# A change to a kernel

A Trainium2 kernel in raw Bass. Each change is traced through the code before it is run; then its result is given, and at the end why.

## The inputs

From the reference program:

~~~python
D_MODEL = 1024
BATCH = 1
SEQ = 1024
DEPTH = 1
DEC_BATCH = 8
DEC_SEQ = 8
PAST_LEN = 1024
PAGE_SIZE = 128
N_HEADS = 8
QK_NOPE = 64
QK_ROPE = 32
V_HEAD = 64
Q_RANK = 384
KV_RANK = 256
MLA_WIDTH = N_HEADS * V_HEAD
QK_SCALE = (QK_NOPE + QK_ROPE) ** -0.5
ROPE_BASE = 10000.0
Q_BLOCK = 128
N_GROUPS = 8
GROUP_DIM = 64
GMLP_WIDTH = N_GROUPS * GROUP_DIM
CHUNK = 128
OFF_KV = Q_RANK
OFF_KR = OFF_KV + KV_RANK
OFF_G = OFF_KR + QK_ROPE
IN_COLS = OFF_G + 2 * GMLP_WIDTH
MIX_WIDTH = MLA_WIDTH + GMLP_WIDTH
D_FF = -(-8 * D_MODEL // (3 * 256)) * 256
EPS = 1e-6
kernel_name = "hymba_mla_gmlp_decoder_step"
_drawn_inputs = setup_inputs
def setup_inputs(seed: int = 0) -> dict:
    key = jax.random.key(seed)
    ks = iter(jax.random.split(key, 32))
    f32 = jnp.float32
    def nrm(shape, scale):
        return jax.random.normal(next(ks), shape, f32) * scale
    def gain(shape):
        return 1.0 + 0.05 * jax.random.normal(next(ks), shape, f32)
    n_pages = PAST_LEN // PAGE_SIZE
    n_used = DEC_BATCH * n_pages
    n_pool = n_used + (n_used + 3) // 4
    page_table = jax.random.permutation(next(ks), n_pool)[:n_used].reshape(DEC_BATCH, n_pages).astype(jnp.int32)
    return {
        "x_prompt": nrm((BATCH, SEQ, D_MODEL), 1.0),
        "x_sample": nrm((DEC_BATCH, DEC_SEQ, D_MODEL), 1.0),
        "cache_ckv": nrm((DEPTH, n_pool, PAGE_SIZE, KV_RANK), 1.0),
        "cache_krope": nrm((DEPTH, n_pool, PAGE_SIZE, QK_ROPE), 1.0),
        "page_table": page_table,
        "norm1_g": gain((DEPTH, D_MODEL)),
        "w_in": nrm((DEPTH, D_MODEL, IN_COLS), D_MODEL ** -0.5),
        "q_norm_g": gain((DEPTH, Q_RANK)),
        "w_q_up": nrm((DEPTH, Q_RANK, N_HEADS * (QK_NOPE + QK_ROPE)), Q_RANK ** -0.5),
        "kv_norm_g": gain((DEPTH, KV_RANK)),
        "w_uk": nrm((DEPTH, KV_RANK, N_HEADS, QK_NOPE), KV_RANK ** -0.5),
        "w_uv": nrm((DEPTH, KV_RANK, N_HEADS, V_HEAD), KV_RANK ** -0.5),
        "v_norm_g": gain((DEPTH, GMLP_WIDTH)),
        "v_norm_b": nrm((DEPTH, GMLP_WIDTH), 0.02),
        "w_spatial": nrm((DEPTH, N_GROUPS, CHUNK, CHUNK), CHUNK ** -0.5),
        "b_spatial": 1.0 + nrm((DEPTH, N_GROUPS, CHUNK), 0.1),
        "out_norm_mla_g": gain((DEPTH, MLA_WIDTH)),
        "out_norm_gmlp_g": gain((DEPTH, GMLP_WIDTH)),
        "w_out": nrm((DEPTH, MIX_WIDTH, D_MODEL), MIX_WIDTH ** -0.5),
        "norm2_g": gain((DEPTH, D_MODEL)),
        "w_gate": nrm((DEPTH, D_MODEL, D_FF), D_MODEL ** -0.5),
        "w_up": nrm((DEPTH, D_MODEL, D_FF), D_MODEL ** -0.5),
        "w_down": nrm((DEPTH, D_FF, D_MODEL), D_FF ** -0.5),
        "final_norm_g": gain((D_MODEL,)),
    }
def setup_inputs(seed=0):
    import zlib
    import numpy as np
    out = dict(_drawn_inputs(seed))
    spreads = {}
    factors = {'v_norm_b': 2.873}
    for name, (base, spread) in spreads.items():
        noise = np.random.default_rng([zlib.crc32(name.encode()), seed]).standard_normal(out[name].shape)
        drawn = base * np.exp(spread * noise) if base else spread * noise
        out[name] = __import__('jax').numpy.asarray(drawn.astype(out[name].dtype))
    for name, factor in factors.items():
        out[name] = (out[name] * factor).astype(out[name].dtype)
    return out
~~~

## The kernel

This version passes the check below. Parts that the changes do not touch are left out, as marked.

~~~python
from contextlib import ExitStack
import concourse.bass as bass
from concourse import mybir
F32 = mybir.dt.float32
F32R = mybir.dt.float32r
I32 = mybir.dt.int32
ALU = mybir.AluOpType
ACT = mybir.ActivationFunctionType
AX = mybir.AxisListType
P = 128
D = 1024
SEQ = 1024
NB, TS = 8, 8
NS = NB * TS
T = SEQ + NS
KD = D // P
H = 8
NOPE, ROPE, VH = 64, 32, 64
QK = NOPE + ROPE
QR, KVR = 384, 256
KQ, KC = QR // P, KVR // P
G, GD = 8, 64
GW = G * GD
KG = GW // P
FF = 2816
NF = FF // P
PAGES, PAGE, POOL = 8, 128, 80
EPS = 1e-6
SCALE = QK ** -0.5
CH = [(0, 384), (384, 384), (768, 320)]
NC = len(CH)
CH1 = [(0, 128), (128, 256), (384, 384), (768, 320)]
J_N1 = 0
J_N2 = J_N1 + len(CH1)
J_N3 = J_N2 + 2 * NC
J_N4 = J_N3 + NC
J_N5 = J_N4 + NC
NT = 9
# ... lines 39 to 45 stand in the diff
N_HEAD = N_IN + KQ + KC + 1
N_OUT = N_HEAD + 2 * PAIRS
N_FF = N_OUT + KD
MIXED = [*range(KG, 2 * KG), *range(KG)]
U_SPLITS, U_LOWS = (3, 4, 5, 6), (4, 5, 6, 7)
SUM_LAG = 3
BODY = 6
def rows(t):
# ... lines 54 to 69 left out
def build(nc, d):
    ctx = ExitStack()
    with ctx:
        class Region:
            def __init__(self, start, end=None):
                self.start, self.here, self.end = start, start, end
            def put(self, name, shape, dt=F32):
                n = 4
                for s in shape[1:]:
                    n *= s
                t = nc.alloc_sbuf_tensor_at(name, shape, dt, offset=self.here)
                self.here += (n + 31) // 32 * 32
                assert self.end is None or self.here <= self.end, name
                return t
        small = Region((nc.sbuf_base + 63) // 64 * 64)
        ident = small.put("ident", [P, P])
# ... lines 86 to 94 stand in the diff
        vgb = Region(rope0).put("vgb", [P, 2, GW])
        g1, gq, gkv = small.put("g1", [P, KD]), small.put("gq", [P, KQ]), small.put("gkv", [P, KC])
        g_mla, g_gmlp = small.put("g_mla", [P, KG]), small.put("g_gmlp", [P, KG])
        g2, gf = small.put("g2", [P, KD]), small.put("gf", [P, KD])
        bs, bs8 = small.put("bs", [P, G]), small.put("bs8", [NS, G])
        pages = small.put("pages", [1, NB * PAGES], I32)
        mhalf = small.put("mhalf", [P, 1])
        stat6, mv = small.put("stat6", [P, 2, 6]), small.put("mv", [P, 2, 2])
        sums = small.put("sums", [P, 3])
        ms, rt = small.put("ms", [P, 4, 3]), small.put("rt", [P, 4, 3])
        ve, rv, ssq = (small.put(n, [P, 4]) for n in ("ve", "rv", "ssq"))
        mx, nmx, sm, rsm = (small.put(n, [P, 4]) for n in ("mx", "nmx", "sm", "rsm"))
        A0 = (small.here + 63) // 64 * 64
        B0 = A0 + 8 * T * KD + 1024
        C0 = B0 + 8 * T * KD
        W0 = C0 + 4 * T * KD + 1024
# ... lines 111 to 113 left out
        reg = Region(W0, R0)
# ... lines 115 to 117 left out
        reg = Region(W0, R0)
# ... lines 119 to 122 left out
        reg = Region(A0, B0)
        hH, hL = reg.put("hH", [P, KD, T], F32R), reg.put("hL", [P, KD, T], F32R)
        reg = Region(B0, C0)
# ... lines 126 to 134 left out
        reg = Region(C0, W0)
        uwH, uwL = reg.put("uwH", [P, KD, GW], F32R), reg.put("uwL", [P, KD, GW], F32R)
        reg = Region(B0, C0 - 4 * KG * T)
# ... lines 138 to 141 left out
        PT1 = reg.here
        ckv = reg.put("ckv", [P, KC, T])
        uvH = reg.put("uvH", [P, KC, P], F32R)
        reg = Region(C0, W0)
        sq1 = Region(C0).put("sq1", [P, 3, KQ, 384])
        aT = reg.put("aT", [P, KG, T])
        ckH, ckL = reg.put("ckH", [P, KC, T], F32R), reg.put("ckL", [P, KC, T], F32R)
        uvL = reg.put("uvL", [P, KC, P], F32R)
        reg = Region(A0, B0)
        kH, kL = reg.put("kH", [P, 2, SEQ], F32R), reg.put("kL", [P, 2, SEQ], F32R)
        qH, qL = reg.put("qH", [P, 2, SEQ], F32R), reg.put("qL", [P, 2, SEQ], F32R)
        hvH, hvL = reg.put("hvH", [P, 8, P], F32R), reg.put("hvL", [P, 8, P], F32R)
        prob = reg.put("prob", [P, prob_at(8)])
        KR0 = reg.here
        kr = reg.put("kr", [P, T])
# ... lines 157 to 173 stand in the diff
        mH, mL = reg.put("mH", [P, 2 * KG, T], F32R), reg.put("mL", [P, 2 * KG, T], F32R)
        sq2 = Region(B0).put("sq2", [P, 3, T])
        x2 = Region(C0, W0).put("x2", [P, KD, T])
        reg = Region(B0, C0)
        h2H, h2L = reg.put("h2H", [P, KD, T], F32R), reg.put("h2L", [P, KD, T], F32R)
        sq3 = Region(B0).put("sq3", [P, 10, 384])
        reg = Region(A0, B0)
        upH, upL, dnH, dnL = ([reg.put(f"{n}{s}", [P, 1024], F32R) for s in range(2)]
# ... lines 182 to 186 left out
        ps = ctx.enter_context(nc.psum_tensor("ps", [P, 8, 512], F32))
        psf = ps[:, :, :].rearrange("p b n -> p (b n)")
        def v_tile(t):
            return vf[:, t, :] if t < NT - 1 else vs[0:NS, :]
        def sem(name):
            return ctx.enter_context(nc.semaphore(name))
        ld_norm1, ld_const, ld_cs, ld_uk, ld_uv = (
            sem(n) for n in ("ld_norm1", "ld_const", "ld_cs", "ld_uk", "ld_uv"))
        ld_x = [sem(f"ld_x{c}") for c in range(len(CH1))]
        ld_x2 = [sem(f"ld_x2_{j}") for j in range(4)]
        raw_full = [sem(f"raw_full{s}") for s in range(2)]
        cp_full = [sem(f"cp_full{s}") for s in range(CB)]
        out_v, out_ckv, out_kr, out_y = sem("out_v"), sem("out_ckv"), sem("out_kr"), sem("out_y")
        made, made_r, sp_masked, split_seen, split_hi, split_lo = (
            sem(n) for n in ("made", "made_r", "sp_masked", "split_seen", "split_hi", "split_lo"))
        nm_sq, nm_sum, nm_pick, nm_column, nm_mean, nm_pow, nm_diag, nm_spread = (
            sem("nm_" + n) for n in ("sq", "sum", "pick", "column", "mean", "pow", "diag", "spread"))
        n1_x, n1_hi, n1_lo = (sem("n1_" + n) for n in ("x", "hi", "lo"))
        v_ready, v_gelu, v_b1, v_b2, v_ve, v_rv, v_n1, v_n2, v_fin, v_hi, v_lo = (
            sem("v_" + n) for n in ("ready", "gelu", "b1", "b2", "ve", "rv", "n1", "n2", "fin", "hi", "lo"))
        sp_ready, sp_free = sem("sp_ready"), sem("sp_free")
        u_ready, u_gelu, u_g, u_sq, u_ve, u_rv, u_gn, u_tr, u_out = (
            sem("u_" + n) for n in ("ready", "gelu", "g", "sq", "ve", "rv", "gn", "tr", "out"))
        z_ready, z_free = sem("z_ready"), sem("z_free")
        kr_a, kr_ok, kr_hi, kr_lo = sem("kr_a"), sem("kr_ok"), sem("kr_hi"), sem("kr_lo")
        n2_x, n2_hi, n2_lo = (sem("n2_" + n) for n in ("x", "hi", "lo"))
        gen_ready, gen_free, gen_hi = sem("gen_ready"), sem("gen_free"), sem("gen_hi")
        q_nope, q_cos, q_rope, q_hi, q_lo, q_s = (
            sem("q_" + n) for n in ("nope", "cos", "rope", "hi", "lo", "s"))
        vg_ready, vg_hi, vg_free = sem("vg_ready"), sem("vg_hi"), sem("vg_free")
        s_ready, s_mx, s_nm, s_exp, s_rc, s_pn, s_pd = (
# ... lines 218 to 227 stand in the diff
        h2_x, h2_hi, h2_lo = sem("h2_x"), sem("h2_hi"), sem("h2_lo")
        gu_ready, f_silu, f_act, f_hi, f_lo, dn_ready, y_free = (
            sem(n) for n in ("gu_ready", "f_silu", "f_act", "f_hi", "f_lo", "dn_ready", "y_free"))
        n5_sq, n5_add, n5_x = sem("n5_sq"), sem("n5_add"), sem("n5_x")
        const_loads = [(vgb, "vgb"), (wbd, "wbd"), (bs, "bs"), (bs8, "bs8"),
                       (gq, "gq"), (gkv, "gkv"), (cmask, "cmask"), (smask, "smask"),
                       (g_mla, "g_mla"), (g_gmlp, "g_gmlp"), (g2, "g2"), (gf, "gf"), (pages, "pages")]
        CONST = 16 * len(const_loads)
# ... lines 236 to 239 left out
        def _(sp_):
            def piece(n, src, width=1024):
                if n >= 2:
                    sp_.wait_ge(split_lo, n - 1)
                sp_.dma_start(raw[:, n % 2, 0:width], src).then_inc(raw_full[n % 2], 16)
            def load_x(c):
                c0, n = CH1[c]
                sp_.dma_start(x1[:, :, c0:c0 + n], d["x"][:, :, c0:c0 + n]).then_inc(ld_x[c], 16)
            load_x(0)
            for t, name in ((ident, "ident"), (g1, "g1")):
                sp_.dma_start(t[:, :], d[name]).then_inc(ld_norm1, 16)
# ... lines 251 to 256 left out
            for t, name in const_loads:
                full = tuple(slice(None) for _ in t.shape)
                sp_.dma_start(t[full], d[name]).then_inc(ld_const, 16)
# ... lines 260 to 263 left out
            sp_.wait_ge(v_fin, NT)
            sp_.dma_start(d["v_out"], vs[0:NS, :]).then_inc(out_v, 16)
            sp_.dma_start(cs[:, :], d["cs"]).then_inc(ld_cs, 16)
            for m in range(KQ + KC + 1):
                piece(N_IN + m, d["w_in"][m])
            for p in range(PAIRS):
                piece(N_HEAD + 2 * p, d["w_qk"][p])
                piece(N_HEAD + 2 * p + 1, d["w_uv"][p], KC * P)
                if p == 0:
                    sp_.wait_ge(n2_x, KQ * NC + KC * NC)
                    sp_.dma_start(d["ckv_out"], ckv[:, :, :]).then_inc(out_ckv, 16)
                    sp_.wait_ge(kr_ok, NC)
                    sp_.dma_start(d["kr_out"], kr[NOPE:QK, :]).then_inc(out_kr, 16)
            for m in range(2):
                piece(N_OUT + m, d["w_out"][m])
            def page_numbers(b):
                return [sp_.value_load(pages[0:1, b * PAGES + j:b * PAGES + j + 1], min_val=0,
                                       max_val=POOL - 1) for j in range(PAGES)]
            def fetch(b, numbers, latents=True, ropes=True):
                for j, page in enumerate(numbers):
                    if latents:
                        src = d["cache"][bass.ds(page, 1), :, :].rearrange("a p n -> (a p) n")
# ... lines 286 to 307 stand in the diff
                if m < 6:
                    j = m - 2
                    sp_.dma_start(x2[:, 2 * j:2 * j + 2, :], d["x"][:, 2 * j:2 * j + 2, :]).then_inc(ld_x2[j], 16)
                piece(N_OUT + m, d["w_out"][m])
            with sp_.Fori(0, NF // 2) as i:
                for j in range(BODY):
                    n = N_FF + j
                    sp_.wait_ge(split_lo, BODY * i + (n - 1))
                    src = d["w_ff"][bass.ds(BODY * i + j, 1), :, :].rearrange("a p n -> (a p) n")
                    sp_.dma_start(raw[:, n % 2, :], src).then_inc(raw_full[n % 2], 16)
            for c, (c0, n) in enumerate(CH):
                for k in (0, KD // 2):
                    half = slice(k, k + KD // 2)
                    sp_.wait_ge(n5_x, KD * c + k + KD // 2)
                    sp_.dma_start(d["y"][:, half, c0:c0 + n], x2[:, half, c0:c0 + n]).then_inc(out_y, 16)
            sp_.wait_ge(out_v, 16)
            sp_.wait_ge(out_ckv, 16)
            sp_.wait_ge(out_kr, 16)
            sp_.wait_ge(out_y, 2 * 16 * NC)
        @block.gpsimd
        def _(pool):
            def split(n, hi, lo, width=1024, turns=0, i=0):
# ... lines 330 to 333 left out
                pool.tensor_scalar(hi, r, 1.0, 0.0, ALU.mult, ALU.add).then_inc(split_hi, 1)
                if lo is not None:
                    pool.wait_ge(split_hi, n + 1 + turns * i)
                    pool.tensor_tensor(lo, r, hi, ALU.subtract).then_inc(split_lo, 1)
# ... lines 338 to 341 left out
            def add_squares(m):
# ... lines 343 to 345 left out
                pool.tensor_tensor(sq2[:, 0, :], sq2[:, 0, :], sq2[:, 1 + m % 2, :],
                                   ALU.add).then_inc(n4_added, 1)
# ... lines 348 to 505 left out
        def _(pe):
# ... lines 507 to 510 left out
            def sum_squares(j, bank, sq, k, n):
                pe.wait_ge(nm_sq, j + 1)
                for kk in range(k):
                    last = nc.tensor.matmul(ps[:, bank, 0:n], ones[:, :], sq[:, kk, 0:n], start=kk == 0,
                                            stop=kk == k - 1)
                last.then_inc(nm_sum, 1)
            def spread(j, bank, n):
                pe.wait_ge(nm_diag, j + 1)
                for i, o in enumerate(offsets(n)):
                    last = nc.tensor.matmul(ps[:, bank, o:o + P], ones[:, :], diag[:, i, :],
                                            start=True, stop=True)
                last.then_inc(nm_spread, 1)
# ... lines 523 to 624 left out
            def query_key(p, i):
                s = p % 2
                if i == 0:
                    pe.wait_ge(split_lo, N_HEAD + 2 * p + 1)
                    if p == 0:
                        pe.wait_ge(n2_lo, 2 * NC)
# ... lines 631 to 683 left out
            def weigh(u):
# ... lines 685 to 699 left out
                def product(kt):
# ... lines 701 to 703 left out
                    if kt == 0 and u >= 2:
                        pe.wait_ge(o_free, u - 1)
# ... lines 706 to 721 left out
            def sample_queries():
                pe.wait_ge(ld_uk, 16)
                pe.wait_ge(q_s, H)
                pe.wait_ge(s_exp, 4 * UNITS)
                for r in range(KC):
                    for h in range(H):
                        last = nc.tensor.matmul(ps[:, r, NS * h:NS * h + NS], ukT[:, h, P * r:P * r + P],
                                                qs[0:NOPE, :, h, :], start=True, stop=True)
                last.then_inc(q4_ready, 1)
# ... lines 731 to 761 stand in the diff
            for qi in range(4):
                score(0, qi)
            for u in range(UNITS):
                p = u // 4
                if u == UNITS - 1:
                    sample_queries()
                weigh(u)
# ... lines 769 to 808 stand in the diff
            last.then_inc(a4, 1)
            sum_squares(J_N3 + NC - 1, 6, sqm, KG, CH[NC - 1][1])
            def sum_x2(c):
                c0, n = CH[c]
                pe.wait_ge(n4_added, KD - 2)
                pe.wait_ge(nm_sq, J_N4 + c + 1)
                for i in range(2):
                    last = nc.tensor.matmul(ps[:, 4 + c, 0:n], ones[:, :], sq2[:, 2 * i, c0:c0 + n],
                                            start=i == 0, stop=i == 1)
                last.then_inc(nm_sum, 1)
            for m in range(KD):
                s = m % 2
                pe.wait_ge(split_lo, N_OUT + m + 1)
                for c, (c0, n) in enumerate(CH):
# ... lines 823 to 825 left out
                    elif q == 0:
                        pe.wait_ge(a4_e, 1)
                    elif q == 1:
                        spread(J_N3 + NC - 1, 6, CH[NC - 1][1])
                    for j, k in enumerate(MIXED):
                        if m == 0:
                            pe.wait_ge(m_lo, 2 * KG * c + j + 1)
# ... lines 833 to 897 left out
        def _(act):
            def hi(out, x, scale=1.0):
                return nc.scalar.activation(out, x, ACT.Copy, scale=scale)
# ... lines 901 to 908 left out
            def hi1(c):
                c0, n = CH1[c]
                for k in range(KD):
                    act.wait_ge(n1_x, KD * c + k + 1)
                    hi(hH[:, k, c0:c0 + n], x1[:, k, c0:c0 + n]).then_inc(n1_hi, 1)
# ... lines 914 to 936 left out
            for t in range(NT + 2):
# ... lines 938 to 943 left out
                if 1 <= t <= NT:
# ... lines 945 to 947 left out
                    nc.scalar.activation(ut[0:m, w % 2, :], mix[0:m, w, :], ACT.Square,
                                         accum_out=ssq[0:m, s:s + 1]).then_inc(u_sq, 1)
# ... lines 950 to 955 left out
            def move(q):
# ... lines 957 to 960 left out
                hi(out, ps[:, q % 4, 0:n]).then_inc(z_free, 1)
# ... lines 962 to 968 left out
            def hi2(j):
# ... lines 970 to 972 left out
                hi(out[:, :, c0:c0 + n], x[:, :, c0:c0 + n]).then_inc(n2_hi, 1)
# ... lines 974 to 987 left out
            for hh in range(2):
                hi(kH[NOPE:QK, hh, :], kr[NOPE:QK, 0:SEQ]).then_inc(kr_hi, 1)
            def move_gen(p, i):
# ... lines 991 to 993 left out
                if i >= 2:
# ... lines 995 to 999 left out
                    hi(qt_[0:NOPE, j % 3, 0:n], ps[0:NOPE, i % 4, 0:n]).then_inc(q_nope, 1)
                else:
                    c0 = 512 * i
                    for hh in range(2):
                        hi(kH[0:NOPE, hh, c0:c0 + 512],
                           ps[NOPE * hh:NOPE * hh + NOPE, i % 4, :]).then_inc(gen_hi, 1)
                if i >= 3:
                    query_hi(p, i - 1)
            def query_hi(p, i):
# ... lines 1009 to 1012 left out
                hi(qH[0:QK, hh, c0:c0 + n], qt_[0:QK, j % 3, 0:n]).then_inc(q_hi, 1)
                if c0 + n == SEQ:
                    hi(qs[0:QK, :, 2 * p + hh, :],
                       qt_[0:QK, j % 3, n:n + NS].rearrange("p (b t) -> p b t", b=NB)).then_inc(q_s, 1)
            def move_values(p):
                for j in range(2):
                    act.wait_ge(vg_ready, 2 * p + j + 1)
                    hi(hvH[:, 4 * j:4 * j + 4, :].rearrange("p x n -> p (x n)"), ps[:, 4 + j, :]).then_inc(vg_hi, 1)
            def exponential(u, qi):
# ... lines 1022 to 1026 left out
                nc.scalar.activation(prob[:, prob_at(qt):prob_at(qt) + n],
                                     psf[:, 1024 * (r % 2):1024 * (r % 2) + n], ACT.Exp,
                                     bias=nmx[:, s:s + 1], scale=SCALE,
                                     accum_out=sm[:, s:s + 1]).then_inc(s_exp, 1)
            def move_weighed(u):
                p, hh, blk = u // 4, u // 2 % 2, u % 2
                act.wait_ge(pv_x, tr_count(u + 1))
                part = slice(VH * hh, VH * hh + VH)
                hi(aT[part, p, 512 * blk:512 * blk + 512], ps[part, 6 + u % 2, :]).then_inc(o_free, 1)
            def move_turned(u):
                blk = u % 2
                for kt in range(4 * (blk + 1)):
# ... lines 1039 to 1043 left out
                    hi(pTH[:, x % 4, c0:512], ps[:, 4 + x % 2, c0:512]).then_inc(t_hi, 1)
# ... lines 1045 to 1058 left out
            def move_queries():
                act.wait_ge(q4_ready, 1)
                for r in range(KC):
                    hi(qlat[:, r, :].rearrange("p (b h t) -> p b h t", b=NB, h=H),
                       ps[:, r, :].rearrange("p (h b t) -> p b h t", b=NB, h=H)).then_inc(q4_e, 1)
                act.wait_ge(q4_ready, 2)
                hi(ctok[:, :], ps[0:NS, 2, 0:KVR]).then_inc(q4_e, 1)
            for u in range(UNITS):
                p = u // 4
                if u == UNITS - 1:
                    move_queries()
                move_turned(u)
# ... lines 1071 to 1103 stand in the diff
                for k in MIXED:
                    x, gain = (aT, g_mla) if k < KG else (gT, g_gmlp)
                    if c == NC - 1 and k == 0:
                        act.wait_ge(n3_x, NC)
                    hi(mH[:, k, c0:c0 + n], x[:, k % KG, c0:c0 + n],
                       gain[:, k % KG:k % KG + 1]).then_inc(m_hi, 1)
            for m in range(KD - 1):
                act.wait_ge(w_free, NC * (m + 1))
# ... lines 1112 to 1118 left out
            def hi4(c):
                c0, n = CH[c]
                for k in range(KD):
                    j = KD * c + k
                    act.wait_ge(h2_x, j + 1)
                    hi(h2H[:, k, c0:c0 + n], htmp[:, j % 4, 0:n]).then_inc(h2_hi, 1)
            for c in range(NC - 1):
                hi4(c)
            def feed_forward(first, i):
                for q in range(2 * NC):
# ... lines 1129 to 1136 left out
                    hi(acH[:, s, c0:c0 + n], av[:, q % 2, 0:n]).then_inc(f_hi, 1)
# ... lines 1138 to 1152 left out
        def _(dve):
            def scaled(out, x, gain, factor):
                return nc.vector.scalar_tensor_tensor(out, x, gain, factor, ALU.mult, ALU.mult)
            def columns(j, bank, width, n, picked=diag):
# ... lines 1157 to 1170 left out
                nc.vector.tensor_reduce(sums[:, 0:k], picked[:, 0:k, :], AX.X, ALU.add).then_inc(nm_column, 1)
                dve.wait_ge(nm_column, j + 1)
                nc.vector.tensor_scalar(ms[:, j % 4, 0:k], sums[:, 0:k], 1.0 / width, EPS,
                                        ALU.mult, ALU.add).then_inc(nm_mean, 1)
            def diagonals(j, n):
# ... lines 1176 to 1179 left out
                nc.vector.tensor_tensor(diag[:, 0:k, :], ident[:, :].unsqueeze(1).broadcast_to((P, k, P)),
                                        rt[:, j % 4, 0:k].unsqueeze(2).broadcast_to((P, k, P)),
                                        ALU.mult).then_inc(nm_diag, 1)
            def factors(j, bank, width, n):
                columns(j, bank, width, n)
                diagonals(j, n)
# ... lines 1186 to 1199 left out
            def weights_lo(n, lo, hi):
                dve.wait_ge(split_hi, n + 1)
                nc.vector.tensor_tensor(lo, raw[:, n % 2, :], hi, ALU.subtract).then_inc(split_lo, 1)
# ... lines 1203 to 1280 left out
            def rope_key(c):
# ... lines 1282 to 1284 left out
                nc.vector.tensor_tensor(kr[NOPE:QK, cols], ps[NOPE:QK, b, 0:n], cs[NOPE:QK, cols],
                                        ALU.mult).then_inc(kr_a, 1)
                if c:
                    dve.wait_ge(kr_ok, c)
                nc.vector.tensor_tensor(qr2[NOPE:QK, 0:n], ps[QK:P, b, 0:n], cs[QK:P, cols],
                                        ALU.mult).then_inc(kr_a, 1)
                dve.wait_ge(kr_a, 2 * c + 2)
                nc.vector.tensor_tensor(kr[NOPE:QK, cols], kr[NOPE:QK, cols], qr2[NOPE:QK, 0:n],
                                        ALU.add).then_inc(kr_ok, 1)
# ... lines 1294 to 1304 left out
            def move_gen(p, i):
                dve.wait_ge(gen_ready, GEN * p + i + 1)
                if i >= 2:
# ... lines 1308 to 1314 left out
                    nc.vector.tensor_tensor(x, ps[NOPE:QK, i % 4, 0:n], cs[NOPE:QK, cols],
                                            ALU.mult).then_inc(q_cos, 1)
# ... lines 1317 to 1321 left out
                    nc.vector.tensor_tensor(qr2[NOPE:QK, 0:n], ps[QK:P, i % 4, 0:n], cs[QK:P, cols],
                                            ALU.mult).then_inc(gen_free, 1)
                    dve.wait_ge(gen_free, GEN * p + i + 1)
                    dve.wait_ge(q_cos, j + 1)
                    nc.vector.tensor_tensor(x, x, qr2[NOPE:QK, 0:n], ALU.add).then_inc(q_rope, 1)
# ... lines 1327 to 1341 left out
            def invert(r):
# ... lines 1343 to 1349 left out
                nc.vector.reciprocal(rsm[:, s], sm[:, s]).then_inc(s_rc, 1)
                if qi == 3:
# ... lines 1352 to 1354 left out
                    nc.vector.tensor_scalar(row, row, rsm[:, s], None, ALU.mult).then_inc(s_pd, 1)
            def maximum(u, qi):
# ... lines 1357 to 1362 left out
                nc.vector.tensor_scalar(nmx[:, s], mx[:, s], -SCALE, None, ALU.mult).then_inc(s_nm, 1)
# ... lines 1364 to 1384 left out
            move_values(0)
            for qi in range(4):
                maximum(0, qi)
                if qi:
                    invert(qi - 1)
            invert(3)
            for u in range(UNITS):
                p = u // 4
# ... lines 1393 to 1416 stand in the diff
                c0, n = CH[c]
                dve.wait_ge(nm_spread, J_N3 + c + 1)
                x = aT[:, :, c0:c0 + n]
# ... lines 1420 to 1443 stand in the diff
                    x, gain = (aT, g_mla) if k < KG else (gT, g_gmlp)
                    if c == 0 and k == 0:
                        factors(J_N3 + NC - 1, 6, GW, CH[NC - 1][1])
                    if c == NC - 1 and k == 0:
                        scale_heads(NC - 1, 6)
                    dve.wait_ge(m_hi, 2 * KG * c + j + 1)
                    nc.vector.scalar_tensor_tensor(mL[:, k, c0:c0 + n], x[:, k % KG, c0:c0 + n],
                                                   gain[:, k % KG:k % KG + 1], mH[:, k, c0:c0 + n],
                                                   ALU.mult, ALU.subtract).then_inc(m_lo, 1)
            def columns4(c):
                columns(J_N4 + c, 4 + c, D, CH[c][1], picked)
            for m in range(KD):
                dve.wait_ge(ld_x2[m // 2], 16)
                for c, (c0, n) in enumerate(CH):
# ... lines 1458 to 1460 left out
                    nc.vector.tensor_tensor(x, x, ps[:, q % 4, 0:n], ALU.add).then_inc(w_free, 1)
# ... lines 1462 to 1492 left out
            def feed_forward(first, i, last_turn=False):
                for q in range(2 * NC):
# ... lines 1495 to 1499 left out
                    nc.vector.tensor_tensor(a, st[:, q % 2, 0:n], ps[:, 2 * (q % 2) + 1, 0:n],
                                            ALU.mult).then_inc(f_act, 1)
# ... lines 1502 to 1506 left out
                for c, (c0, n) in enumerate(CH):
                    for m in range(KD):
# ... lines 1509 to 1511 left out
                        nc.vector.tensor_tensor(x, x, ps[:, 4 + r % 4, 0:n], ALU.add).then_inc(y_free, 1)
# ... lines 1513 to 1534 left out
def kernel(**inputs):
# ... lines 1536 to 1541 left out
    arr = {"x": x.T.reshape(KD, P, T).transpose(1, 0, 2)}
# ... lines 1543 to 1558 left out
    arr["bs8"] = np.tile(a["b_spatial"][0][:, :TS].T, (NB, 1))
# ... lines 1560 to 1570 left out
    ckv = a["cache_ckv"][0]
# ... lines 1572 to 1584 left out
        arr[name] = _by_tile(a[key][0], k)
    arr["gf"] = _by_tile(a["final_norm_g"], KD)
    pos = np.concatenate([np.arange(SEQ), np.tile(NEW + np.arange(TS), NB)]).astype(f)
    inv = (10000.0 ** (-np.arange(half, dtype=f) / half)).astype(f)
    ang = (pos[None, :] * inv[:, None]).astype(f)
    cs = np.zeros((P, T), f)
    cs[NOPE:QK] = np.tile(np.cos(ang), (2, 1))
    cs[QK:P] = np.concatenate([-np.sin(ang), np.sin(ang)])
    arr["cs"] = cs
    arr["ident"] = np.eye(P, dtype=f)
    arr["cmask"] = np.where(np.arange(P)[None, :] <= np.arange(P)[:, None], 0, -1e30).astype(f)
# ... lines 1596 to 1602 stand in the diff
        v = np.ascontiguousarray(v)
        sent["in_" + name] = v
        dram[name] = nc.dram_tensor("in_" + name, v.shape, mybir.dt.from_np(v.dtype), kind="ExternalInput").ap()
    for name, shape in (("y", (P, KD, T)), ("ckv_out", (P, KC, T)), ("kr_out", (ROPE, T)), ("v_out", (NS, GW))):
        dram[name] = nc.dram_tensor("out_" + name, shape, F32, kind="ExternalOutput").ap()
    build(nc, dram)
    got = run_bass_kernel_spmd(nc, [sent], core_ids=[0]).results[0]
    y = got["out_y"].transpose(1, 0, 2).reshape(D, T).T
# ... lines 1611 to 1616 left out
~~~

## The check

Each version is built for the chip and then run in the instruction-level simulator with its race detector on. The run must end, and the outputs must be finite and agree with the reference within bounds. A version can fail by a data race, a semaphore race, a deadlock, NaN or inf, wrong values, a read of memory that it has not written, or a refusal by the build. The simulator fills memory that was never written with NaN and refuses most reads of bytes that still belong to an earlier tile.

## Change 1, to the kernel above

~~~diff
--- before.py
+++ after.py
@@ -39,7 +39,8 @@
 PAIRS = H // 2
 UNITS = 4 * PAIRS
 REC = 2 * KVR
-CB = 3
+CB = 4
+DUOS = NB // 2
 NEW = PAGES * PAGE
 GEN = 2 * NC + 2
 N_V, N_SP, N_U, N_IN = 0, 4, 5, 9
@@ -86,9 +87,8 @@
         ones = small.put("ones", [P, P])
         cmask, cmaskR = small.put("cmask", [P, P]), small.put("cmaskR", [P, P], F32R)
         identR = small.put("identR", [P, P], F32R)
-        mask0 = small.here
-        smask = small.put("smask", [NS, NB, NS])
-        qr2 = Region(mask0, small.here).put("qr2", [P, 384])
+        smask = small.put("smask", [P, DUOS, NS])
+        qr2 = small.put("qr2", [P, 384])
         diag = small.put("diag", [P, 3, P])
         rope0 = small.here
         cs = small.put("cs", [P, T])
@@ -157,17 +157,21 @@
         qt_ = reg.put("qt", [P, 3, 384])
         qs = reg.put("qs", [P, NB, H, TS])
         reg = Region(A0, KR0)
-        cp1, cp2 = reg.put("cp1", [P, PAGES, REC]), reg.put("cp2", [P, PAGES, REC])
+        cp2, cp3 = reg.put("cp2", [P, PAGES, REC]), reg.put("cp3", [P, PAGES, REC])
         assert reg.here == A0 + 4 * 8 * SEQ
-        cpr = Region(C0 + 4 * KG * T, W0).put("cpr", [P, CB, PAGES, PAGE])
-        sp = reg.put("sprob", [NS, 2, NEW + NS])
+        sp = reg.put("sprob", [P, 2, NEW + NS])
+        cpr2, cpr3 = reg.put("cpr2", [P, PAGES, PAGE]), reg.put("cpr3", [P, PAGES, PAGE])
+        otok = Region(KR0 + 4 * T, B0).put("otok", [P, DUOS, KVR])
+        cpr0, cpr1 = (Region(PT1 + 4 * T * r).put(f"cpr{r}", [P, PAGES, PAGE]) for r in range(KC))
+        cpr = [cpr0, cpr1, cpr2, cpr3]
+        cp1 = Region(C0 + 4 * KG * T, W0).put("cp1", [P, PAGES, REC])
         reg = Region(B0, PT0)
         olat = reg.put("olat", [P, KC, 512])
-        cp = [reg.put("cp0", [P, PAGES, REC]), cp1, cp2]
+        cp = [reg.put("cp0", [P, PAGES, REC]), cp1, cp2, cp3]
         qlat, ctok = reg.put("qlat", [P, KC, 512]), reg.put("ctok", [NS, KVR])
         reg = Region(PT0, PT1)
         uvr = reg.put("uvr", [P, KC, GW])
-        spT = reg.put("spT", [P, PAGES + 1, NS])
+        spT = reg.put("spT", [P, PAGES + 1, P])
         sqm = reg.put("sqm", [P, KG, 384])
         ukT = Region(R0).put("ukT", [NOPE, H, KVR])
         reg = Region(A0, B0)
@@ -218,10 +222,10 @@
             sem("s_" + n) for n in ("ready", "mx", "nm", "exp", "rc", "pn", "pd"))
         t_ready, t_hi, t_free, pv_x, o_free = (sem(n) for n in ("t_ready", "t_hi", "t_free", "pv_x", "o_free"))
         q4_ready, q4_e = sem("q4_ready"), sem("q4_e")
-        s4_ready, s4_mk, s4_mx, s4_nm, s4_exp, s4_rc, s4_n = (
-            sem("s4_" + n) for n in ("ready", "mk", "mx", "nm", "exp", "rc", "n"))
-        t4_ready, t4_a, t4_b, pv4, o4, a4, a4_e = (
-            sem(n) for n in ("t4_ready", "t4_a", "t4_b", "pv4", "o4", "a4", "a4_e"))
+        s4_ready, s4_mk, s4_mx, s4_nm, s4_exp, s4_rc = (
+            sem("s4_" + n) for n in ("ready", "mk", "mx", "nm", "exp", "rc"))
+        t4_ready, t4_a, t4_b, t4_new, pv4, o4_tok, o4_ready, o4, a4, a4_e = (
+            sem(n) for n in ("t4_ready", "t4_a", "t4_b", "t4_new", "pv4", "o4_tok", "o4_ready", "o4", "a4", "a4_e"))
         n3_x = sem("n3_x")
         m_hi, m_lo, w_ready, w_free = sem("m_hi"), sem("m_lo"), sem("w_ready"), sem("w_free")
         n4_sq, n4_added = sem("n4_sq"), sem("n4_added")
@@ -286,22 +290,28 @@
                         sp_.dma_start(cp[b % CB][:, j, :], src).then_inc(cp_full[b % CB], 16)
                     if ropes:
                         src = d["cache_r"][bass.ds(page, 1), :, :].rearrange("a p n -> (a p) n")
-                        sp_.dma_start(cpr[NOPE:QK, b % CB, j, :], src).then_inc(cp_full[b % CB], 16)
+                        sp_.dma_start(cpr[b % CB][NOPE:QK, j, :], src).then_inc(cp_full[b % CB], 16)
             sp_.wait_ge(gen_ready, GEN * PAIRS)
             sp_.wait_ge(ld_const, CONST)
             fetch(0, page_numbers(0), ropes=False)
             sp_.wait_ge(split_lo, N_OUT + 2)
             sp_.dma_start(ukT[:, :, :], d["w_ukT"]).then_inc(ld_uk, 16)
             sp_.wait_ge(vg_ready, 2 * PAIRS)
-            fetch(0, page_numbers(0), latents=False)
+            fetch(1, page_numbers(1), ropes=False)
+            sp_.wait_ge(out_ckv, 16)
+            sp_.wait_ge(n2_lo, 2 * NC)
+            for b in range(2):
+                fetch(b, page_numbers(b), latents=False)
             sp_.wait_ge(s_ready, 4 * UNITS)
-            for b in range(1, CB):
-                fetch(b, page_numbers(b))
+            for b in range(2, CB):
+                fetch(b, page_numbers(b), ropes=False)
             sp_.wait_ge(pv_x, tr_count(UNITS))
+            for b in range(2, CB):
+                fetch(b, page_numbers(b), latents=False)
             sp_.dma_start(uvr[:, :, :], d["w_uvr"]).then_inc(ld_uv, 16)
             for b in range(CB, NB):
                 numbers = page_numbers(b)
-                sp_.wait_ge(pv4, b - CB + 1)
+                sp_.wait_ge(pv4, (b - CB) // 2 + 1)
                 fetch(b, numbers)
             sp_.wait_ge(m_lo, 2 * KG * NC)
             for m in range(2, KD):
@@ -731,31 +741,67 @@
                 for r in range(KC):
                     last = nc.tensor.transpose(ps[0:NS, 2, P * r:P * r + P], ckv[:, r, SEQ:T], ident[:, :])
                 last.then_inc(q4_ready, 1)
-            def sample_scores(b):
-                pe.wait_ge(cp_full[b % CB], 2 * 16 * PAGES * (b // CB + 1))
-                if b == 0:
+            def sample_scores(g):
+                for b in (2 * g, 2 * g + 1):
+                    pe.wait_ge(cp_full[b % CB], 2 * 16 * PAGES * (b // CB + 1))
+                if g == 0:
                     pe.wait_ge(q4_e, 3)
-                elif b == 1:
+                elif g == 1:
                     pe.wait_ge(t_free, tr_count(UNITS))
                 else:
-                    pe.wait_ge(s4_exp, b - 1)
-                    pe.wait_ge(t4_b, b - 1)
-                q = slice(NS * b, NS * b + NS)
-                for part in range(3):
-                    bank = 3 * (b % 2) + part
-                    if part == 1 and 3 <= b <= 4:
-                        pe.wait_ge(n3_x, b - 2)
-                    for r in range(3):
-                        w = qlat[:, r, q] if r < 2 else qs[NOPE:QK, b, :, :].rearrange("p h t -> p (h t)")
-                        if part < 2:
-                            pg = slice(4 * part, 4 * part + 4)
-                            x = cp[b % CB][:, pg, P * r:P * r + P] if r < 2 else cpr[NOPE:QK, b % CB, pg, :]
-                            out = ps[0:NS, bank, :].rearrange("p (g n) -> p g n", g=4)
-                        else:
-                            x = ckv[:, r, SEQ:T] if r < 2 else kr[NOPE:QK, SEQ:T]
-                            out = ps[0:NS, bank, 0:NS]
-                        last = nc.tensor.matmul(out, w, x, start=r == 0, stop=r == 2)
+                    pe.wait_ge(s4_exp, g - 1)
+                    pe.wait_ge(t4_new, g - 1)
+                    pe.wait_ge(n3_x, 2)
+                bank = 3 * (g % 2)
+                for r in range(3):
+                    for part in range(2):
+                        pg = slice(4 * part, 4 * part + 4)
+                        for i in range(2):
+                            b = 2 * g + i
+                            q = slice(NS * b, NS * b + NS)
+                            w = qlat[:, r, q] if r < 2 else qs[NOPE:QK, b, :, :].rearrange("p h t -> p (h t)")
+                            x = cp[b % CB][:, pg, P * r:P * r + P] if r < 2 else cpr[b % CB][NOPE:QK, pg, :]
+                            out = ps[NS * i:NS * i + NS, bank + part, :].rearrange("p (g n) -> p g n", g=4)
+                            nc.tensor.matmul(out, w, x, start=r == 0, stop=r == 2)
+                for r in range(3):
+                    w = (qlat[:, r, 2 * NS * g:2 * NS * g + 2 * NS] if r < 2 else
+                         qs[NOPE:QK, 2 * g:2 * g + 2, :, :].rearrange("p b h t -> p (b h t)"))
+                    x = ckv[:, r, SEQ:T] if r < 2 else kr[NOPE:QK, SEQ:T]
+                    last = nc.tensor.matmul(ps[:, bank + 2, 0:NS], w, x, start=r == 0, stop=r == 2)
                 last.then_inc(s4_ready, 1)
+            def sample_turn(g):
+                pe.wait_ge(s4_exp, g + 1)
+                if g:
+                    pe.wait_ge(t4_a, g)
+                    pe.wait_ge(t4_b, g)
+                else:
+                    pe.wait_ge(o_free, UNITS)
+                for j in range(PAGES):
+                    nc.tensor.transpose(ps[:, 6 + j // 4, P * (j % 4):P * (j % 4) + P],
+                                        sp[:, g % 2, P * j:P * j + P], ident[:, :])
+                nc.tensor.transpose(ps[0:NS, 3 * (g % 2) + 2, NS:NS + P], sp[:, g % 2, NEW:NEW + NS],
+                                    ident[:, :]).then_inc(t4_ready, 1)
+            def sample_product(g):
+                pe.wait_ge(t4_a, g + 1)
+                pe.wait_ge(t4_b, g + 1)
+                pe.wait_ge(t4_new, g + 1)
+                bank = 3 * (g % 2) + 2
+                nc.tensor.matmul(ps[:, bank, KVR:2 * KVR], spT[0:NS, PAGES, :], ctok[:, :], start=True, stop=False)
+                for j in range(PAGES):
+                    for i in range(2):
+                        last = nc.tensor.matmul(ps[NS * i:NS * i + NS, bank, KVR:2 * KVR],
+                                                spT[:, j, NS * i:NS * i + NS],
+                                                cp[(2 * g + i) % CB][:, j, KVR:2 * KVR],
+                                                start=False, stop=j == PAGES - 1)
+                last.then_inc(pv4, 1)
+            def sample_latents(g):
+                pe.wait_ge(o4_tok, g + 1)
+                if g == 3:
+                    pe.wait_ge(o4, KC)
+                for r in range(KC):
+                    last = nc.tensor.transpose(ps[:, g % 3, P * r:P * r + P], otok[:, g, P * r:P * r + P],
+                                               ident[:, :])
+                last.then_inc(o4_ready, 1)
             for i in range(GEN):
                 query_key(0, i)
             values(0)
@@ -769,40 +815,29 @@
                 if u % 4 == 3 and u < UNITS - 1:
                     values(p + 1)
             sample_scores(0)
-            for b in range(NB):
-                pe.wait_ge(s4_n, b + 1)
-                if b:
-                    pe.wait_ge(t4_a, b)
-                else:
-                    pe.wait_ge(o_free, UNITS)
-                for j in range(PAGES):
-                    nc.tensor.transpose(ps[:, 6, NS * j:NS * j + NS], sp[:, b % 2, P * j:P * j + P],
-                                        ident[0:NS, 0:NS])
-                nc.tensor.transpose(ps[0:NS, 3 * (b % 2) + 2, NS:2 * NS], sp[:, b % 2, NEW:NEW + NS],
-                                    ident[0:NS, 0:NS]).then_inc(t4_ready, 1)
-                if b + 1 < NB:
-                    sample_scores(b + 1)
-                if 1 <= b <= 2:
-                    sum_squares(J_N3 + b - 1, 3 * (b % 2) + 1, sqm, KG, CH[b - 1][1])
-                pe.wait_ge(t4_a, b + 1)
-                pe.wait_ge(t4_b, b + 1)
-                if b:
-                    pe.wait_ge(o4, b)
-                for r in range(KC):
-                    out = ps[:, 7, NS * r:NS * r + NS]
-                    for j in range(PAGES):
-                        nc.tensor.matmul(out, cp[b % CB][:, j, KVR + P * r:KVR + P * r + P], spT[:, j, :],
-                                         start=j == 0, stop=False)
-                    last = nc.tensor.matmul(out, ctok[:, P * r:P * r + P], spT[0:NS, PAGES, :],
-                                            start=False, stop=True)
-                last.then_inc(pv4, 1)
-                if 1 <= b <= 2:
-                    spread(J_N3 + b - 1, 3 * (b % 2) + 1, CH[b - 1][1])
-            pe.wait_ge(o4, NB)
-            pe.wait_ge(s4_exp, NB)
+            sample_scores(1)
+            sample_turn(0)
+            sum_squares(J_N3, 0, sqm, KG, CH[0][1])
+            sample_product(0)
+            sum_squares(J_N3 + 1, 1, sqm, KG, CH[1][1])
+            sample_turn(1)
+            spread(J_N3, 0, CH[0][1])
+            sample_product(1)
+            spread(J_N3 + 1, 1, CH[1][1])
+            sample_scores(2)
+            sample_turn(2)
+            sample_product(2)
+            sample_scores(3)
+            sample_latents(0)
+            sample_latents(1)
+            sample_turn(3)
+            sample_latents(2)
+            sample_product(3)
+            sample_latents(3)
+            pe.wait_ge(o4, KC * DUOS)
             pe.wait_ge(ld_uv, 16)
             for h in range(H):
-                out = ps[VH * (h % 2):VH * (h % 2) + VH, 0, NS * (h // 2):NS * (h // 2) + NS]
+                out = ps[VH * (h % 2):VH * (h % 2) + VH, 2, NS * (h // 2):NS * (h // 2) + NS]
                 for r in range(KC):
                     last = nc.tensor.matmul(out, uvr[:, r, VH * h:VH * h + VH], olat[:, r, NS * h:NS * h + NS],
                                             start=r == 0, stop=r == KC - 1)
@@ -1071,33 +1106,45 @@
                 if u % 4 == 3 and u < UNITS - 1:
                     move_values(p + 1)
             move_weighed(UNITS - 1)
-            def sample_exp(b):
-                s = b % 2
-                act.wait_ge(s4_nm, b + 1)
-                if b >= 2:
-                    act.wait_ge(t4_ready, b - 1)
-                nc.scalar.activation(sp[:, s, :], psf[0:NS, 1536 * s:1536 * s + NEW + NS], ACT.Exp,
-                                     bias=nmx[0:NS, s:s + 1], scale=SCALE,
-                                     accum_out=sm[0:NS, s:s + 1]).then_inc(s4_exp, 1)
+            def sample_exp(g):
+                s = g % 2
+                act.wait_ge(s4_nm, g + 1)
+                if g >= 2:
+                    act.wait_ge(t4_ready, g - 1)
+                    act.wait_ge(s4_rc, g - 1)
+                nc.scalar.activation(sp[:, s, :], psf[:, 1536 * s:1536 * s + NEW + NS], ACT.Exp,
+                                     bias=nmx[:, s:s + 1], scale=SCALE,
+                                     accum_out=sm[:, s:s + 1]).then_inc(s4_exp, 1)
+            def move_sample_turned(g):
+                act.wait_ge(t4_ready, g + 1)
+                if g:
+                    act.wait_ge(pv4, g)
+                hi(spT[:, 0:4, :].rearrange("p j n -> p (j n)"), ps[:, 6, :]).then_inc(t4_a, 1)
+            def move_sample_product(g):
+                act.wait_ge(pv4, g + 1)
+                act.wait_ge(s4_rc, g + 1)
+                hi(otok[:, g, :], ps[:, 3 * (g % 2) + 2, KVR:2 * KVR],
+                   rsm[:, g % 2:g % 2 + 1]).then_inc(o4_tok, 1)
             def squares3(c):
                 c0, n = CH[c]
                 if c:
                     act.wait_ge(nm_sum, J_N3 + c)
                 squares(J_N3 + c, sqm[:, :, 0:n], aT[:, :, c0:c0 + n])
+            act.wait_ge(o_free, UNITS)
+            squares3(0)
             sample_exp(0)
-            for b in range(NB):
-                act.wait_ge(t4_ready, b + 1)
-                if b:
-                    act.wait_ge(pv4, b)
-                hi(spT[:, 0:PAGES, :].rearrange("p j n -> p (j n)"), ps[:, 6, :]).then_inc(t4_a, 1)
-                if b + 1 < NB:
-                    sample_exp(b + 1)
-                if b == 0:
-                    act.wait_ge(o_free, UNITS)
-                if b < 2:
-                    squares3(b)
+            move_sample_turned(0)
+            sample_exp(1)
+            squares3(1)
+            move_sample_product(0)
+            move_sample_turned(1)
+            move_sample_product(1)
+            for g in range(2, DUOS):
+                sample_exp(g)
+                move_sample_turned(g)
+                move_sample_product(g)
             act.wait_ge(a4, 1)
-            hi(aT[:, :, SEQ:T], ps[:, 0, 0:KG * NS].rearrange("p (k n) -> p k n", k=KG)).then_inc(a4_e, 1)
+            hi(aT[:, :, SEQ:T], ps[:, 2, 0:KG * NS].rearrange("p (k n) -> p k n", k=KG)).then_inc(a4_e, 1)
             act.wait_ge(a4_e, 1)
             squares3(NC - 1)
             for c, (c0, n) in enumerate(CH):
@@ -1393,24 +1440,36 @@
                 move_turned(u)
                 if u % 4 == 3 and u < UNITS - 1:
                     move_values(p + 1)
-            def sample_max(b):
-                s = b % 2
-                new = psf[0:NS, 1536 * s + NEW:1536 * s + NEW + NS]
-                dve.wait_ge(s4_ready, b + 1)
-                nc.vector.tensor_tensor(new, new, smask[:, b, :], ALU.add).then_inc(s4_mk, 1)
-                dve.wait_ge(s4_mk, b + 1)
-                nc.vector.tensor_reduce(mx[0:NS, s:s + 1], psf[0:NS, 1536 * s:1536 * s + NEW + NS], AX.X,
+            def sample_max(g):
+                s = g % 2
+                new = psf[:, 1536 * s + NEW:1536 * s + NEW + NS]
+                dve.wait_ge(s4_ready, g + 1)
+                nc.vector.tensor_tensor(new, new, smask[:, g, :], ALU.add).then_inc(s4_mk, 1)
+                dve.wait_ge(s4_mk, g + 1)
+                nc.vector.tensor_reduce(mx[:, s:s + 1], psf[:, 1536 * s:1536 * s + NEW + NS], AX.X,
                                         ALU.max).then_inc(s4_mx, 1)
-                dve.wait_ge(s4_mx, b + 1)
-                nc.vector.tensor_scalar(nmx[0:NS, s:s + 1], mx[0:NS, s:s + 1], -SCALE, None,
+                dve.wait_ge(s4_mx, g + 1)
+                nc.vector.tensor_scalar(nmx[:, s:s + 1], mx[:, s:s + 1], -SCALE, None,
                                         ALU.mult).then_inc(s4_nm, 1)
-            def sample_norm(b):
-                s = b % 2
-                dve.wait_ge(s4_exp, b + 1)
-                nc.vector.reciprocal(rsm[0:NS, s:s + 1], sm[0:NS, s:s + 1]).then_inc(s4_rc, 1)
-                dve.wait_ge(s4_rc, b + 1)
-                nc.vector.tensor_scalar(sp[:, s, :], sp[:, s, :], rsm[0:NS, s:s + 1], None,
-                                        ALU.mult).then_inc(s4_n, 1)
+            def sample_sum(g):
+                s = g % 2
+                dve.wait_ge(s4_exp, g + 1)
+                if g >= 2:
+                    dve.wait_ge(o4_tok, g - 1)
+                nc.vector.reciprocal(rsm[:, s:s + 1], sm[:, s:s + 1]).then_inc(s4_rc, 1)
+            def move_sample_turned(g):
+                dve.wait_ge(t4_ready, g + 1)
+                if g:
+                    dve.wait_ge(pv4, g)
+                nc.vector.tensor_copy(spT[:, 4:8, :].rearrange("p j n -> p (j n)"), ps[:, 7, :]).then_inc(t4_b, 1)
+                nc.vector.tensor_copy(spT[0:NS, PAGES, :],
+                                      ps[0:NS, 3 * (g % 2) + 2, NS:NS + P]).then_inc(t4_new, 1)
+            def move_latents(g):
+                dve.wait_ge(o4_ready, g + 1)
+                for r in range(KC):
+                    out = olat[:, r, :].rearrange("p (h b t) -> p b h t", h=H, b=NB)[:, 2 * g:2 * g + 2, :, :]
+                    nc.vector.tensor_copy(out, ps[:, g % 3, P * r:P * r + P].rearrange(
+                        "p (b h t) -> p b h t", b=2, h=H)).then_inc(o4, 1)
             dve.wait_ge(s_pn, 3 * UNITS)
             dve.wait_ge(s_pd, UNITS)
             def scale_heads(c, bank):
@@ -1420,24 +1479,24 @@
                 nc.vector.tensor_tensor(x, x, ps[:, bank, 0:n].unsqueeze(1).broadcast_to((P, KG, n)),
                                         ALU.mult).then_inc(n3_x, 1)
             sample_max(0)
-            sample_norm(0)
-            for b in range(NB):
-                dve.wait_ge(t4_ready, b + 1)
-                if b:
-                    dve.wait_ge(pv4, b)
-                nc.vector.tensor_copy(spT[0:NS, PAGES, :],
-                                      ps[0:NS, 3 * (b % 2) + 2, NS:2 * NS]).then_inc(t4_b, 1)
-                if b + 1 < NB:
-                    sample_max(b + 1)
-                    sample_norm(b + 1)
-                if 1 <= b <= 2:
-                    factors(J_N3 + b - 1, 3 * (b % 2) + 1, GW, CH[b - 1][1])
-                dve.wait_ge(pv4, b + 1)
-                out = olat[:, :, :].rearrange("p r (h n) -> p r h n", h=H)[:, :, :, TS * b:TS * b + TS]
-                nc.vector.tensor_copy(out, ps[:, 7, 0:KC * NS].rearrange("p (r h t) -> p r h t", r=KC,
-                                                                       h=H)).then_inc(o4, 1)
-                if 1 <= b <= 2:
-                    scale_heads(b - 1, 3 * (b % 2) + 1)
+            sample_sum(0)
+            move_sample_turned(0)
+            sample_max(1)
+            factors(J_N3, 0, GW, CH[0][1])
+            sample_sum(1)
+            move_sample_turned(1)
+            scale_heads(0, 0)
+            factors(J_N3 + 1, 1, GW, CH[1][1])
+            scale_heads(1, 1)
+            for g in range(2, DUOS):
+                sample_max(g)
+                sample_sum(g)
+                if g == DUOS - 1:
+                    move_latents(0)
+                    move_latents(1)
+                move_sample_turned(g)
+            for g in range(2, DUOS):
+                move_latents(g)
             dve.wait_ge(a4, 1)
             for c, (c0, n) in enumerate(CH):
                 for j, k in enumerate(MIXED):
@@ -1596,7 +1655,8 @@
     b_, t_ = np.arange(NS) // TS, np.arange(NS) % TS
     qtok = np.arange(NS) % TS
     see = (b_[None, None, :] == np.arange(NB)[None, :, None]) & (t_[None, None, :] <= qtok[:, None, None])
-    arr["smask"] = np.where(see, 0, -1e30).astype(f)
+    hide = np.where(see, 0, -1e30).astype(f)
+    arr["smask"] = hide.reshape(NS, NB // 2, 2, NS).transpose(2, 0, 1, 3).reshape(P, NB // 2, NS)
     nc = bacc.Bacc("TRN2", target_bir_lowering=False, num_devices=1)
     dram, sent = {}, {}
     for name, v in arr.items():
~~~

### Trace

1. Hunks in order.
 - CB goes from 3 to 4, and DUOS=4 is new.
 - smask becomes [P,4,64], and qr2 gets its own bytes.
 - Placements: cp2/cp3 at A0; sp on 128 partitions; cpr2/cpr3 behind sp; otok after kr; cpr0/cpr1 on ckv; cp1 at C0+4*KG*T; spT becomes [P,9,128].
 - Semaphores: s4_n goes; t4_new, o4_tok and o4_ready arrive.
 - SP: the fetch order and the pv4 threshold change.
 - PE: scores, turn, product and latents work on pairs of batches; a4 moves to bank 2.
 - ACT: exp, turned copy and scaled otok copy.
 - DVE: max, reciprocal, two spT copies, olat copies.
 - Host: smask is reordered.

2. Sizes.
 - cp2 and cp3 take 16384 bytes each, 32768 in all, so the assert `reg.here == A0 + 4 * 8 * SEQ` holds.
 - sp is 2*1088*4=8704. It covers hvH/hvL (8192) and 512 bytes of prob; cpr2/cpr3 add 8192 inside prob, bounded by KR0.
 - otok (4096) lies inside qt (4608), so qs is not touched.
 - cp1 needs 16384 of the 18432 left after aT.
 - uvr+spT+sqm = 4096+4608+6144 = 14848. pTH is indexed [.., x%4, 512], 8192 bytes; its low half has the same size if it mirrors it, giving 16384. The defining lines are left out.
 - `small` grows by 512 bytes (2560 against 2048). W0..R0 is left out, so no total can be formed.

3. Do cpr0/cpr1 destroy live ckv? Each takes 4096 bytes at PT1+4352*r, partitions 64-95, which is columns 0..1023 of ckv[:, r]. The products still read `ckv[:, r, SEQ:T]`, columns 1024 on, which are untouched. The last whole-row readers are the output DMA and the ckH/ckL split. SP has `wait_ge(out_ckv, 16)` and `wait_ge(n2_lo, 2 * NC)` before those fetches. Closed.

4. Is cp1 loaded over live ckH/ckL? `sp_.wait_ge(vg_ready, 2 * PAIRS)` follows gen_ready GEN*PAIRS, so key and value generation have finished reading. cp2/cp3 replace kH..qL after s_ready 4*UNITS. cpr2/cpr3 replace prob after pv_x tr_count(UNITS). Those reads are over.

5. cp_full counts: latents 8*16 plus ropes 8*16 give 256 per batch, matching `2 * 16 * PAGES * (b // CB + 1)`. Batches 4 and 5 wait pv4≥1, and 6 and 7 wait pv4≥2. Product 0 follows scores 0 on PE and reads cp0/cp1; product 1 reads cp2/cp3. Each slot's first-round count was waited for before its refill, so no intermediate value of a second round meets a first-round wait.

6. Scores, g=0: banks 0, 1, 2 after q4_e 3. Batch 0 writes partitions 0-63 and batch 1 writes 64-127. Does the second `start` at r==0 wipe the first? The Trainium skill's PSUM page says start clears the bank only on the written quadrants, here 0-1 against 2-3. Both halves survive. Part 2 uses 128 stationary columns in bank 2. K=32 at row 64 comes after K=128 on overlapping rows, and both batches use the same row tile. All 128 partitions of 0:1088 are written before max reads them.

7. Mask: hide[query,b,key] becomes reshape(64,4,2,64).transpose(2,0,1,3), so partition = 64*i+query, then duo, then key. qlat is (b h t), so column 128g+64i+8h+t agrees, and query%8=t agrees.

8. Turn 0: s4_exp 1 and o_free UNITS free banks 6 and 7. Eight [128,128] transposes fill both banks. The new-key transpose goes to bank 2, columns 64:192, after exp 0 read columns 0:64. ACT copies bank 6 and DVE copies bank 7 and bank 2, so the engines use different banks.

9. Product 0: `start=True` on K=64, M=128 into bank 2 columns 256:512 sets bits on all four quadrants. The sixteen page matmuls with start=False then add in halves. Batch i uses spT columns 64i..64i+63 with its own cp slot. New-key probabilities of other batches are zero through the mask. Normalisation moved to the otok copy, scaled by rsm per partition, after `s4_rc`.

10. Does scores 2 overwrite bank 2 while ACT still reads product 0? It waits s4_exp 1, t4_new 1 and n3_x 2, none of them o4_tok. Earlier on PE, however, product 1 waited t4_a≥2. That increment comes from ACT's move_sample_turned(1), issued after move_sample_product(0), and the PSUM page describes ScalarE's queue as strict FIFO. So product 0's copy precedes it. For g=3, product 2's t4_a≥3 likewise follows the copy of product 1 from bank 5. Closed.

11. Slot reuse: exp 2 waits t4_ready 1 (sp slot 0) and s4_rc 1 (sm). sample_sum(2) waits o4_tok 1 (rsm). nmx for g=2 is rewritten after s4_ready 3, which follows s4_exp 1. spT is rewritten by both engines after pv4≥g. For g=3 the numbers are 2, 2, 2, and pv4 3.

12. Norm sums: sum_squares bank 0 follows s4_exp 1. squares3(1) waits nm_sum J_N3+1 before reusing sqm. scale_heads(0) waits the spread before factors of chunk 1 reuse diag. sqm itself overlays pT bytes, and ACT's move_weighed waited pv_x for the last unit.

13. Deadlock walk.
 - PE turn 1 needs exp 1, which needs DVE max 1; DVE reaches it after turned(0).
 - DVE factors(0) needs sum_squares 0, issued before product 0.
 - PE sum_squares 1 needs squares3(1), which ACT issues after exp 1 and before waiting on pv4.
 - DVE turned(1) needs turn 1, which comes before spread 0.
 - Scores 2 needs n3_x 2; DVE gives it after spread 1, which PE issued before scores 2.
 - For g=3, DVE move_latents(0) and (1) need o4_ready 1 and 2; PE issues those before turn 3, and they need only o4_tok 2.
 - latents(2) needs o4_tok 3, which ACT gives before exp 3; latents(3) needs o4≥2, already given.
 - No cycle appears.

14. Latent banks: g%3 = 0, 1, 2, 0. Banks 0 and 1 follow exp 2. Bank 2 follows o4_tok 3. The second use of bank 0 follows o4≥KC. o4 ends at 2*4=8, as awaited. a4 writes bank 2 after that. The q==0 wait on a4_e precedes the q==2 use of bank 2. olat keeps (h b t), as the a4 matmul slices it.

15. Operands: the DVE adds and copies take one PSUM input. The ACT scale AP is rsm, [P,1]. otok overwrites qt after its last splits, which precede the scores.

16. No fault follows from the printed lines. The riskiest access is the bank 2 rewrite by scores 2, closed by `pe.wait_ge(t4_a, g + 1)` in product 1 together with ACT's order. What remains open is the unseen space total and pT size. The forecast is a pass.

Verdict before the run: it passes the check (chance of passing: 83 in 100).

### Result

The version passed the check. It also gave the right result on a Trainium2 chip.

## Why change 1 passed

A near version failed with a data race:

~~~text
PsumBankConflict: PSUM bank conflict (core 0): DVE READ(ps) and the earlier PE WRITE(ps) both use PSUM bank 0, partitions 0-31, and nothing orders them: the earlier instruction is PE instruction #2564 and engine DVE is only synchronized with PE instructions through #2562.
Prior Instruction I-5642 :  PE Matmult out=[dt.float32@ps_set+384:[[4096, 128], [1, 128]]] in=[dt.float32@ident_49_set:[[128, 128], [1, 128]], dt.float32@otok_132_set+384:[[1024, 128], [1, 128]]] start_tensor_calc=True stop_tensor_calc=True is_transpose=True tile_size=(128, 128) tile_position=(0, 0)  update:S[o4_ready]++1
[cut]
~~~

From that version to this one:

~~~diff
--- before.py
+++ after.py
@@ -797,7 +797,9 @@
             def sample_latents(g):
                 pe.wait_ge(o4_tok, g + 1)
+                if g == 3:
+                    pe.wait_ge(o4, KC)
                 for r in range(KC):
-                    last = nc.tensor.transpose(ps[:, g // 2, KVR * (g % 2) + P * r:KVR * (g % 2) + P * r + P],
-                                               otok[:, g, P * r:P * r + P], ident[:, :])
+                    last = nc.tensor.transpose(ps[:, g % 3, P * r:P * r + P], otok[:, g, P * r:P * r + P],
+                                               ident[:, :])
                 last.then_inc(o4_ready, 1)
             for i in range(GEN):
@@ -1466,7 +1468,6 @@
                 dve.wait_ge(o4_ready, g + 1)
                 for r in range(KC):
-                    c0 = KVR * (g % 2) + P * r
                     out = olat[:, r, :].rearrange("p (h b t) -> p b h t", h=H, b=NB)[:, 2 * g:2 * g + 2, :, :]
-                    nc.vector.tensor_copy(out, ps[:, g // 2, c0:c0 + P].rearrange(
+                    nc.vector.tensor_copy(out, ps[:, g % 3, P * r:P * r + P].rearrange(
                         "p (b h t) -> p b h t", b=2, h=H)).then_inc(o4, 1)
             dve.wait_ge(s_pn, 3 * UNITS)
~~~

The place easiest to break is the new hand-over of latents through PSUM. PE issues `sample_latents(0)` and `sample_latents(1)` back to back, while DVE copies each duo out in `move_latents`. Those copies wait only on `dve.wait_ge(o4_ready, g + 1)`, and `sample_latents(1)` waits only on `o4_tok`, not on any of those copies, so PE can write duo 1 while DVE still reads duo 0.

The near version put both duos in one bank: `ps[:, g // 2, KVR * (g % 2) + P * r...`. Its message shows PE #2564 writing `ps` at +384 from `otok` at +384. That is g=1, r=1 (256+128), in bank 0. DVE was ordered with PE only through #2562, so the reader is duo 0's copy: #2564 itself gives the second `o4_ready`, for which duo 1's copies wait. The columns were disjoint, but the Trainium skill's PSUM page says two engines collide by bank and 32-partition quadrant, not by address; the message applies the same rule.

Here `ps[:, g % 3, P * r:P * r + P]` gives duos 0, 1 and 2 banks 0, 1 and 2. Only duo 3 returns to bank 0, and `pe.wait_ge(o4, KC)` holds it until both of duo 0's copies, the first two increments of `o4`, are done. Banks 0 and 1 were released by `s4_exp` 3, awaited in turn 2. Bank 2 is released by `o4_tok` 3. The chip run also gave the right result.

The trace in hindsight. Step 14 decided it: banks 0, 1, 2, 0, with the one reuse held by `o4` at KC=2, and 2*4=8 at the end. It did not spell out that neighbouring duos must differ in bank. Step 16 instead ranked the bank 2 rewrite by scores 2 as riskiest; that access is real and step 10 closes it. The sizes 16384, 8704, 4096, 14848 and the growth of 512 recount correctly. Steps 2, 4, 12 and 15 leaned on left-out lines: the W0 to R0 space, the pT placement, and the last readers of overlaid buffers. The pass settles the space total and shows no reported race on those overlays.

To carry over. When a change lets PE write the next PSUM result while DVE still copies the previous one, check that consecutive results lie in different banks or different 32-partition quadrants, since disjoint columns do not help, and that each return to a bank waits on the copy's semaphore or on a later one that covers the copy.
